# A change to a kernel

A Trainium2 kernel in raw Bass. Each change is traced through the code before it is run; then its result is given, and at the end why.

## The inputs

From the reference program:

~~~python
D_MODEL = 1024
BATCH = 1
SEQ = 1024
DEPTH = 1
GLA_HEADS = 4
GLA_DK = 64
GLA_DV = 128
GLA_RANK = 16
GLA_GATE_TEMP = 16.0
GLA_CHUNK = 64
GLA_WIDTH = GLA_HEADS * GLA_DV
DIFF_HEADS = 4
DIFF_DH = 64
DIFF_DV = 2 * DIFF_DH
DIFF_WIDTH = DIFF_HEADS * DIFF_DV
Q_BLOCK = 128
MIX_WIDTH = GLA_WIDTH + DIFF_WIDTH
REL_BUCKETS = 32
REL_MAX_DIST = 128
D_FF = 2816
CONV_WIDTH = 3
N_MOD = 6
EPS = 1e-6
IN_SIZES = (
    GLA_HEADS * GLA_DK,
    GLA_HEADS * GLA_DK,
    GLA_WIDTH,
    GLA_WIDTH,
    GLA_RANK,
    GLA_RANK,
    DIFF_HEADS * 2 * DIFF_DH,
    DIFF_HEADS * 2 * DIFF_DH,
    DIFF_WIDTH,
)
IN_TOTAL = sum(IN_SIZES)
_first_inputs = first_inputs
_narrow_inputs = first_inputs
DEPTH_2 = 2
GRID_W = 64
CTX_LEN = 256
MIX_WIDTH_2 = D_MODEL
S5_WIDTH = (3 * MIX_WIDTH_2) // 4
FNET_WIDTH = MIX_WIDTH_2 - S5_WIDTH
S5_H = 16
S5_GROUPS = S5_WIDTH // S5_H
S5_P = 64
FNET_GROUPS = 4
FNET_GW = FNET_WIDTH // FNET_GROUPS
POOL_WIDTH = MIX_WIDTH_2 // 2
CONV_K = 3
def setup_inputs(seed=0):
    out = dict(first_inputs(seed))
    for name, value in second_inputs(seed + 1).items():
        if name != "x":
            out[name + "_2"] = value
    return out
def setup_inputs(seed=0):
    import zlib
    import numpy as np
    out = dict(_drawn_inputs(seed))
    spreads = {}
    factors = {'diff_lambda_q1': 30.656,
     'diff_lambda_q2': 8.0,
     'ctx_2': 64.0,
     'c_ctx_2': 64.0,
     'norm_g_2': 8.0,
     'ada_b_2': 3.869,
     's5_lam_re_2': 64.0,
     's5_lam_im_2': 37.728,
     's5_log_step_2': 58.92,
     's5_b_re_2': 49.072,
     's5_b_im_2': 43.24,
     's5_c_re_2': 53.624,
     's5_c_im_2': 50.536,
     's5_d_2': 7.824,
     's5_glu_w_2': 2.905,
     's5_glu_b_2': 42.532,
     'pool_scale_2': 41.186,
     'final_g_2': 8.005}
    for name, (base, spread) in spreads.items():
        noise = np.random.default_rng([zlib.crc32(name.encode()), seed]).standard_normal(out[name].shape)
        drawn = base * np.exp(spread * noise) if base else spread * noise
        out[name] = __import__('jax').numpy.asarray(drawn.astype(out[name].dtype))
    for name, factor in factors.items():
        out[name] = (out[name] * factor).astype(out[name].dtype)
    return out
~~~

## The kernel

This version passes the check below. Parts that the changes do not touch are left out, as marked.

~~~python
import numpy as np
import concourse.bass as bass
from concourse import mybir
from contextlib import ExitStack
F32 = mybir.dt.float32
F32R = mybir.dt.float32r
ACT = mybir.ActivationFunctionType
ALU = mybir.AluOpType
P = 128
D = 1024
L = 1024
KD = D // P
# ... lines 13 to 17 left out
DK = 64
# ... lines 19 to 28 left out
K5 = S5W // P
# ... lines 30 to 63 left out
def in_pairs(engine, n, body, after_first=lambda: None):
# ... lines 65 to 68 left out
    if n >= 4:
        with engine.Fori(1, n // 2) as turn:
# ... lines 71 to 82 left out
class Streams:
    def __init__(self, nc, ctx):
        self.staged = [ctx.enter_context(nc.sbuf_tensor(f"w_staged{s}", [P, D], F32)) for s in range(2)]
        self.hi = [ctx.enter_context(nc.sbuf_tensor(f"w_hi{s}", [P, D], F32R)) for s in range(2)]
        self.lo = [ctx.enter_context(nc.sbuf_tensor(f"w_lo{s}", [P, D], F32R)) for s in range(2)]
        self.loaded = [ctx.enter_context(nc.semaphore(f"w_loaded{s}")) for s in range(2)]
        self.hi_ready = ctx.enter_context(nc.semaphore("w_hi_ready"))
        self.split = ctx.enter_context(nc.semaphore("w_split"))
        self.done = ctx.enter_context(nc.semaphore("strip_done"))
        self.evacuated = ctx.enter_context(nc.semaphore("strip_evacuated"))
        self.loads = [0, 0]
        self.ready = 0
        self.late = False
        self.strips = 0
        self.taken = 0
def project(nc, st, name, weights, n, kb, rhs_hi, rhs_lo, tokens, evacuator, evacuate, store=None, before=(), beside=None, stats=None,
            after=None, ahead=(), tail=None, late=False, early=0, vector_low=False, warm=0):
    base, loads, taken, ready = st.strips, tuple(st.loads), st.taken, st.ready
    pieces = [(a, min(BANK, tokens - a)) for a in range(0, tokens, BANK)]
    banks = len(pieces)
    second_late = st.late
    units = [weights[i] for i in range(n)] + list(ahead)
    widths = [w.shape[-1] for w in units]
# ... lines 106 to 111 stand in the diff
            def load(i):
                if i >= 2:
                    sp.wait_ge(st.split, base + i - 1)
                sp.dma_start(st.staged[i % 2][:, 0:widths[i]], units[i]).then_inc(st.loaded[i % 2], 16)
            def begin():
                if beside is not None:
                    beside.first(sp)
                for b in before:
                    b.sync(sp)
                    if b is lead:
                        for i in range(ready, ready + early):
                            load(i)
                if beside is not None:
                    beside.sync(sp)
            def put(i):
                if store.back is not None and i:
                    take_back(i - 1)
                sp.wait_ge(st.evacuated, taken + i + 1)
                sp.dma_start(store.to(i), store.places[i % 2][:, 0:tokens]).then_inc(store.stored[i % 2], 16)
            def take_back(i):
                sp.wait_ge(store.stored[i % 2], 16 * (i // 2) + 16)
                store.back(sp, i)
            if ready:
                begin()
            for i in range(ready + early, len(units)):
                load(i)
                if i == 1:
                    begin()
                if store is not None and 2 <= i < n:
                    put(i - 2)
            if store is not None:
# ... lines 143 to 149 stand in the diff
                engine.wait_ge(store.stored[i % 2], 16 * (i // 2))
            evacuate(i, i % 2, ps[i % 2][:, 0:tokens]).then_inc(st.evacuated, 1)
        @block.scalar
        def _(act):
# ... lines 154 to 164 left out
            def settle(i):
                if evacuator == "scalar":
                    take_out(act, i)
                if stats is not None:
# ... lines 169 to 172 left out
            for b in before:
                if b is lead and second_late:
# ... lines 175 to 177 left out
            for i in range(2, n):
                high(i)
                if beside is not None:
                    beside.scalar(act, i)
                settle(i - 2)
            for i in range(n, n + 2):
                if stats is not None and i == n + 1:
# ... lines 185 to 195 stand in the diff
                for b in before:
                    b.gpsimd(pool)
            if second_late:
                pool.wait_ge(st.split, base + 2)
            for i in () if vector_low else range(ready, len(units) - (late or stats is not None) if len(ahead) else n):
# ... lines 201 to 206 left out
                if beside is not None:
                    beside.gpsimd(pool, i)
        @block.vector
        def _(dve):
# ... lines 211 to 216 left out
            for b in before:
                if b is lead and second_late:
# ... lines 219 to 221 left out
                if b is lead and beside is not None:
# ... lines 223 to 233 left out
            for i in range(n):
                if stats is not None and i == n - 1:
                    last_strip()
                    if beside is not None:
                        beside.vector(dve, i)
                    break
# ... lines 240 to 243 left out
                if beside is not None:
                    beside.vector(dve, i)
                if after is not None:
                    dve.wait_ge(st.evacuated, taken + i + 1)
                    after(dve, i)
                if stats is not None:
                    stats.adds(dve, [i])
        @block.tensor
        def _(pe):
            def products(i, k, pieces=pieces):
                for part, (w, r) in enumerate(((st.hi, rhs_hi), (st.hi, rhs_lo), (st.lo, rhs_hi))):
# ... lines 255 to 262 stand in the diff
            pe.wait_ge(st.split, base + 1)
            for k in range(kb + LAG):
                if k < kb:
                    lead.reached(pe, k)
                    if k == 0 and lead.halved:
                        pe.wait_ge(lead.nm.half_split, lead.half0 + 1)
                        products(0, 0, pieces[:1])
                    pe.wait_ge(lead.nm.split, lead.split0 + k + 1)
                    products(0, k, pieces[1:] if k == 0 and lead.halved else pieces)
                if k == LAG:
                    pe.wait_ge(st.split, base + 2)
                if k >= LAG:
                    products(1, k - LAG)
# ... lines 276 to 281 stand in the diff
                stats.last_sums(pe)
    st.strips += n
    st.taken += n
    st.ready = len(ahead)
    st.late = late
    st.loads = [loads[0] + 16 * ((n + 1) // 2), loads[1] + 16 * (n // 2)]
def odd_mixer(nc, g, st, rhs_hi, rhs_lo, odd, proj, before, ahead):
    S = 4
# ... lines 290 to 295 left out
    base, loads, taken = st.strips, tuple(st.loads), st.taken
# ... lines 297 to 300 left out
    with ExitStack() as ctx:
# ... lines 302 to 352 left out
        def _(pe):
            def products(i, k):
                for part, (w, r) in enumerate(((st.hi, rhs_hi), (st.hi, rhs_lo), (st.lo, rhs_hi))):
                    for a in range(0, L, BANK):
                        last = nc.tensor.matmul(ps[i % 2][:, a:a + BANK], w[i % 2][:, k * P:(k + 1) * P], r[:, k, a:a + BANK],
                                                start=(k == 0 and part == 0), stop=(k == KD - 1 and part == 2))
                if k == KD - 1:
                    last.then_inc(st.done, 1)
# ... lines 361 to 372 left out
            for k in range(KD + LAG):
# ... lines 374 to 378 left out
                elif k < KD:
                    pe.wait_ge(before.nm.split, before.split0 + k + 1)
                    products(0, k)
                if k >= LAG:
                    products(1, k - LAG)
            for i in range(2, n):
# ... lines 385 to 389 left out
                for k in range(KD):
                    products(i, k)
# ... lines 392 to 446 left out
    st.ready = len(ahead)
    st.late = True
# ... lines 449 to 458 stand in the diff
        self.squared = ctx.enter_context(nc.semaphore("norm_squared"))
        self.added = ctx.enter_context(nc.semaphore("norm_added"))
        self.summed = ctx.enter_context(nc.semaphore("norm_summed"))
        self.rooted = ctx.enter_context(nc.semaphore("norm_rooted"))
        self.inverted = ctx.enter_context(nc.semaphore("norm_inverted"))
# ... lines 464 to 500 left out
class InverseRms(Part):
    def __init__(self, nc, g, nm, ctx, name, x, kb, tokens, rstd=None, psum=None, squares=None, acc=None, cols=None, halved=False):
        self.nc, self.g, self.nm, self.x, self.kb = nc, g, nm, x, kb
        self.tiles = tokens // P
        self.sq = squares
        if squares is None:
            self.sq = [ctx.enter_context(nc.sbuf_tensor(f"sq_{name}{s}", [P, tokens], F32))[:, :] for s in range(2)]
        self.acc = acc
        if acc is None:
            self.acc = ctx.enter_context(nc.sbuf_tensor(f"acc_{name}", [P, tokens], F32))[:, :]
        self.rstd, self.in_sbuf, self.placed0 = rstd, rstd is not None, nm.n_placed
        nm.n_placed += self.in_sbuf
        if cols is None:
            cols = ctx.enter_context(nc.sbuf_tensor(f"rms_cols_{name}", [P, whole_lines(tokens // P)], F32))[:, 0:tokens // P]
        self.cols = cols
        if psum is None:
            psum = ctx.enter_context(nc.psum_tensor(f"ps_{name}", [P, -(-tokens // BANK) * BANK], F32))
        self.ps = psum
        if rstd is None:
            self.rstd = psum[:, 0:tokens]
        self.strips0, self.added0, self.n0, self.half0, self.halved = nm.n_strips, nm.n_added, nm.n_norms, nm.n_half_out, halved
        self.warm = halved
        nm.n_strips += kb
        nm.n_added += kb - halved
# ... lines 525 to 533 left out
    def last_squares(self, act, out):
        k = self.kb - 1
# ... lines 536 to 543 left out
    def adds(self, dve, ks=None):
        nc, nm = self.nc, self.nm
        for k in range(self.kb) if ks is None else ks:
# ... lines 547 to 552 left out
    def mean(self, dve, ps=None):
        dve.wait_ge(self.nm.summed, self.n0 + 1)
        self.nc.vector.tensor_scalar(self.cols[:, :], (self.ps if ps is None else ps)[:, 0:self.tiles], 1.0 / (self.kb * P), EPS,
# ... lines 556 to 564 left out
    def last_sums(self, pe):
        k = self.kb - 1
# ... lines 567 to 575 left out
    def sums(self, pe):
        pe.wait_ge(self.nm.added, self.added0 + self.kb)
# ... lines 578 to 589 left out
    def scalar(self, act):
        self.squares(act, range(self.kb))
# ... lines 592 to 600 left out
class ScaleSplit(Part):
    def __init__(self, nc, g, nm, ctx, name, x, kb, weight, scale, shift, hi, lo, rstd, t, halved=False):
        self.nc, self.g, self.nm, self.x, self.kb, self.t, self.rstd = nc, g, nm, x, kb, t, rstd
        self.gain = ctx.enter_context(nc.sbuf_tensor(f"gain_{name}", [P, whole_lines(kb)], F32))[:, 0:kb]
        self.weight, self.scale, self.shift, self.hi, self.lo = weight, scale, shift, hi, lo
        self.split0, self.gain0, self.scaled0 = nm.n_split, nm.n_gains, nm.n_scaled
        self.half0, self.halved = nm.n_half_split, halved
        self.half_scaled0 = nm.n_half_scaled
        nm.n_half_scaled += halved
        nm.n_half_split += halved
        nm.n_split += kb
        nm.n_gains += 1
        nm.n_scaled += kb
# ... lines 614 to 616 left out
    def apply(self, dve):
        nc, nm, t = self.nc, self.nm, self.t
        for k in range(self.kb + 1):
# ... lines 620 to 628 left out
            if k < self.kb:
# ... lines 630 to 640 left out
    def scalar(self, act):
# ... lines 642 to 646 left out
        for k in range(self.halved, self.kb):
            act.wait_ge(self.nm.scaled, self.scaled0 + k + 1)
            self.nc.scalar.activation(self.hi[:, k, :], self.t[k % 2], ACT.Identity, bias=self.shift[:, k:k + 1]).then_inc(self.nm.hi_ready, 1)
class RunningRms(InverseRms):
    def __init__(self, nc, g, nm, ctx, name, x, kb, tokens, psum, squares, cols=None):
        super().__init__(nc, g, nm, ctx, name, x, kb, tokens, None, psum, squares, squares[0], cols)
        self.warm = True
        nm.n_strips, nm.n_added = self.strips0, self.added0
        self.squared = ctx.enter_context(nc.semaphore(f"squared_{name}"))
        self.counted = ctx.enter_context(nc.semaphore(f"counted_{name}"))
# ... lines 657 to 660 left out
    def count(self, pe, k):
        pe.wait_ge(self.squared, k + 1)
        for j in range(self.tiles):
            last = self.nc.tensor.matmul(self.ps[:, j:j + 1], self.sq[k % len(self.sq)][:, j * P:(j + 1) * P], self.g.ones[:, 0:1],
                                         start=(k == 0 and j == 0), stop=(k == self.kb - 1 and j == self.tiles - 1))
        last.then_inc(self.counted if k < self.kb - 1 else self.nm.summed, 1)
class NormaliseSplit(Part):
    def __init__(self, nc, g, nm, ctx, name, x, kb, weight, scale, shift, hi, lo, rms, t, summed=False, inverted=False, also=None):
        self.nm, self.rms, self.summed, self.inverted, self.also = nm, rms, summed, inverted, also
        self.split = ScaleSplit(nc, g, nm, ctx, name, x, kb, weight, scale, shift, hi, lo, rms.rstd, t, rms.halved)
        self.kb, self.split0, self.half0 = kb, self.split.split0, self.split.half0
# ... lines 672 to 681 left out
    def scalar(self, act):
        if not self.summed:
            self.rms.squares(act, range(self.kb))
# ... lines 685 to 687 left out
    def tensor(self, pe):
# ... lines 689 to 691 left out
        if self.also is not None:
            self.also.wait(pe, 0)
    def reached(self, pe, k):
        if self.also is not None and k == self.kb // 2:
            self.also.wait(pe, 1)
class SplitParts(Part):
    def __init__(self, nc, nm, x, kb, hi, lo, halved=False):
        self.nc, self.nm, self.x, self.kb, self.hi, self.lo = nc, nm, x, kb, hi, lo
        self.split0, self.half0, self.halved = nm.n_split, nm.n_half_split, halved
        nm.n_half_split += halved
        nm.n_split += kb
# ... lines 703 to 723 left out
class LoadStrips(Part):
    def __init__(self, x, dram, loaded, scalar_reads=False):
        self.x, self.dram, self.loaded, self.scalar_reads = x, dram, loaded, scalar_reads
# ... lines 727 to 764 left out
class S5Parameters:
# ... lines 766 to 770 left out
    def __init__(self, nc, g, f, ctx, par):
        def tile(name, cols, dt=F32):
            return ctx.enter_context(nc.sbuf_tensor(name, [P, cols], dt))[:, :]
        self.nc, self.g, self.f, self.par = nc, g, f, par
        self.lam, work = tile("s5_lam", 3 * GROUPS), tile("s5_work", 12 * GROUPS)
        self.pw = tile("s5_pw", 2 * (CT + 1) * GROUPS)
        self.pa, self.pb = tile("s5_pa", CT * GROUPS), tile("s5_pb", CT * GROUPS)
        self.b_in, self.wide_tmp = tile("s5_b", 2 * GROUPS * SH), tile("s5_tmp", GROUPS * SH)
        self.bits = tile("s5_bits", GROUPS, mybir.dt.int32)
        self.lam_loaded = ctx.enter_context(nc.semaphore("s5_lam_loaded"))
        self.loaded = ctx.enter_context(nc.semaphore("s5_par_in_loaded"))
        self.by_dve = ctx.enter_context(nc.semaphore("s5_by_dve"))
        self.by_act = ctx.enter_context(nc.semaphore("s5_by_act"))
        self.by_pool = ctx.enter_context(nc.semaphore("s5_par_by_pool"))
        self.raised = ctx.enter_context(nc.semaphore("s5_raised"))
        self.factored = ctx.enter_context(nc.semaphore("s5_factored"))
        self.out = par_views(par)
        part = lambda t, i: t[:, i * GROUPS:(i + 1) * GROUPS]
        self.lam_re, self.lam_im, self.step = (part(self.lam, i) for i in range(3))
        (self.ar, self.ai, self.turns, self.sin, self.sin_h, self.mag, self.cos, self.f_re, self.f_im, self.den, self.t0,
         self.t1) = (part(work, i) for i in range(12))
        self.powers = self.pw.rearrange("p (k c g) -> p k c g", c=2, g=GROUPS)
        self.count = 0
# ... lines 794 to 797 left out
    def sync(self, sp):
        for to, name in ((self.b_in, "s5_b"), (self.par[:, 2 * GROUPS * SH:4 * GROUPS * SH], "s5_c")):
            sp.dma_start(to, self.g.dram[name]).then_inc(self.loaded, 16)
# ... lines 801 to 920 left out
    def place_inputs(self, pool, half):
# ... lines 922 to 928 left out
        to, x, y, op = (("bb_re", b_re, b_im, ALU.subtract), ("bb_im", b_im, b_re, ALU.add))[half]
        at = 3 + 3 * half
        pool.wait_ge(by_pool, at)
        v.tensor_tensor(out[to], x, wide(self.f_re), ALU.mult).then_inc(by_pool, 1)
        v.tensor_tensor(tmp, y, wide(self.f_im), ALU.mult).then_inc(by_pool, 1)
        pool.wait_ge(by_pool, at + 2)
        v.tensor_tensor(out[to], out[to], tmp, op).then_inc(by_pool, 1)
def front(nc, g, st, nm, lam, x_in, mixed, cond):
    PIECES = 4
    HALF = KD // 2 * BANK
    with ExitStack() as ctx:
# ... lines 940 to 950 left out
        row = [ctx.enter_context(nc.sbuf_tensor(f"ada_row{s}", [P, BANK], F32)) for s in range(PIECES)]
# ... lines 952 to 976 left out
        def _(act):
# ... lines 978 to 998 left out
            act.wait_ge(line.stored, 16)
# ... lines 1000 to 1006 left out
        def _(pe):
            pe.wait_ge(silu_ready, 1)
            def piece(i):
# ... lines 1010 to 1046 left out
def projections(nc, g, st, x_in, qk, fwd, mixed, kst_tok, decay, norm, hi, lo, cond, image_stored):
# ... lines 1048 to 1059 left out
    base, loads = st.strips, tuple(st.loads)
# ... lines 1061 to 1068 left out
    with ExitStack() as ctx:
# ... lines 1070 to 1083 left out
        stored = g.early("v_stored")
# ... lines 1085 to 1101 left out
        def _(sp):
            def piece(p):
# ... lines 1104 to 1173 left out
        def _(pe):
            def products(i, k):
                for part, (u, r) in enumerate(((st.hi, hi), (st.hi, lo), (st.lo, hi))):
                    for a in range(0, L, BANK):
                        last = nc.tensor.matmul(ps[i % 2][:, a:a + BANK], u[i % 2][:, k * P:(k + 1) * P], r[:, k, a:a + BANK],
                                                start=(k == 0 and part == 0), stop=(k == KD - 1 and part == 2))
                if k == KD - 1:
                    last.then_inc(st.done, 1)
# ... lines 1182 to 1206 left out
            def turn_tiles(j):
# ... lines 1208 to 1210 left out
                else:
                    pe.wait_ge(stored, j)
# ... lines 1213 to 1240 left out
        def _(dve):
# ... lines 1242 to 1305 left out
            for i in range(n):
                if i < N_IN:
                    place_strip(i)
                elif i > N_IN:
                    j = i - 1 - N_IN
                    dve.wait_ge(turned, j + 1)
                    nc.vector.tensor_copy(vtok[:, :, j, :], ps_v[:, :, :]).then_inc(stored, 1)
# ... lines 1313 to 1323 left out
            nc.vector.tensor_copy(vtok[:, :, 2 * HEADS - 1, :], ps_v[:, :, :]).then_inc(stored, 1)
    st.strips += n
    st.ready = 0
    st.loads = [loads[0] + 16 * ((n + 1) // 2), loads[1] + 16 * (n // 2)]
def gla_mixer(nc, g, mixed, kd, vtok, qk, fwd, kst_tok, decay, states):
# ... lines 1329 to 1332 left out
    with ExitStack() as ctx:
# ... lines 1334 to 1347 left out
        done = g.early("gla_done")
# ... lines 1349 to 1368 left out
        def _(sp):
            def back(to, at, n, loaded):
                sp.dma_start(to, g.dram["spill"][at:at + n].rearrange("n p t -> p n t")).then_inc(loaded, 16)
# ... lines 1372 to 1532 left out
class BiasLine:
    def __init__(self, nc, g, ctx, onehot, line):
        self.nc, self.g, self.onehot, self.line = nc, g, onehot, line
        self.table = ctx.enter_context(nc.sbuf_tensor("rel_table", [BUCKETS, HEADS], F32))
        self.loaded = g.early("bias_loaded")
        self.looked_up = g.early("bias_looked_up")
        self.copied = g.early("bias_copied")
        self.stored = g.early("bias_line_stored")
    def load(self, act):
        act.dma_start(self.table[:, :], self.g.dram["rel_table"]).then_inc(self.loaded, 16)
        act.dma_start(self.onehot, self.g.dram["onehot"]).then_inc(self.loaded, 16)
# ... lines 1544 to 1552 left out
    def store(self, act):
        act.wait_ge(self.copied, LINE // BANK)
        act.dma_start(self.g.dram["line"], self.line).then_inc(self.stored, 16)
def bias_image(g, engine, image_stored, piece):
    t, h = piece // HEADS, piece % HEADS
    rows = bass.AP(tensor=g.dram["line"].tensor, offset=h * LINE + L - P - t * P, ap=[[LINE, 1], [1, P], [1, L]])
    engine.dma_start(g.dram["bias"][h:h + 1, t * P:(t + 1) * P, :], rows).then_inc(image_stored, 16)
def diff_lambda(nc, g, lam, ctx):
# ... lines 1561 to 1566 left out
    def load(act):
        act.dma_start(rows[:, :, :].rearrange("p a d -> p (a d)"), g.dram["lambda"].to_broadcast([P, 4 * DK])).then_inc(loaded, 16)
# ... lines 1569 to 1583 left out
class Positions(Part):
    def __init__(self, nc, g, ctx, room):
        self.nc, self.g = nc, g
        self.row, self.part, self.step = room[:, 0, :].bitcast(mybir.dt.int32), room[:, 1, :].bitcast(mybir.dt.int32), room[:, 2:4, :]
        self.loaded = g.early("pos_loaded")
        self.by_dve = g.early("pos_by_dve")
# ... lines 1590 to 1610 left out
def general_bias(nc, g, image_stored):
# ... lines 1612 to 1614 left out
    with ExitStack() as ctx:
# ... lines 1616 to 1626 left out
        stored = g.early("general_stored")
        block = ctx.enter_context(nc.Block())
        @block.sync
        def _(sp):
            uneven = sp.value_load(g.uneven[0:1, 0:1], min_val=0, max_val=1)
            with sp.If(uneven > 0):
# ... lines 1633 to 1637 left out
                for t in range(TT):
                    sp.wait_ge(by_dve, (t + 1) * C)
                    sp.dma_start(g.dram["bias"][:, t * P:(t + 1) * P, :].rearrange("h p k -> p h k"), bias[:, :, :]).then_inc(stored, 16)
                sp.wait_ge(stored, 16 * TT)
        @block.vector
        def _(dve):
            v = nc.vector
            uneven = dve.value_load(g.uneven[0:1, 0:1], min_val=0, max_val=1)
            with dve.If(uneven > 0):
# ... lines 1647 to 1661 left out
                for t in range(TT):
                    at = t * C
                    if t:
                        dve.wait_ge(by_dve, at)
                        dve.wait_ge(stored, 16 * t)
# ... lines 1667 to 1680 left out
def diff_attention(nc, g, st, mixed, kd, vtok, lam, image_stored):
    N = HEADS * TT
    base, loads = st.strips, tuple(st.loads)
    with ExitStack() as ctx:
# ... lines 1685 to 1717 left out
        def score_bank(n, i, piece):
            return piece + (2 + n % 2 if i else 0)
# ... lines 1720 to 1745 left out
        def _(pe):
            def scores(n):
                h = n // TT
                pe.wait_ge(q_ready, n + 1)
                for half in range(2):
                    if n:
                        pe.wait_ge(biased, 2 * n - 1 + half)
                    for i in range(2):
                        row, piece = slice(DK * i, DK * i + DK), half ^ (i * n % 2)
                        at = piece * BANK
                        last = nc.tensor.matmul(ps_s[:, score_bank(n, i, piece), :], qs[n % 2][row, :], kd[row, h, at:at + BANK],
# ... lines 1757 to 1869 left out
    st.ready = 2
class ChunksBack:
    def __init__(self, nc, g, ctx, u, norm, spilled, most, last):
        self.nc, self.g, self.u, self.norm, self.spilled, self.most, self.last = nc, g, u, norm, spilled, most, last
    def load(self, sp, i):
        if i == 0:
            sp.wait_ge(self.spilled, 16)
            sp.wait_ge(self.norm.nm.scaled, self.norm.split.scaled0 + KD)
        n = P // SH
# ... lines 1879 to 1884 stand in the diff
        pe.wait_ge(self.last, 16 * CT)
class StepMatrices:
    N = GROUPS // MB
    OPS = 12
    def __init__(self, nc, g, ctx, room, par):
        def tile(name, shape):
            return ctx.enter_context(nc.sbuf_tensor(name, shape, F32))
        self.nc, self.g = nc, g
        self.of = par_views(par)
        self.bp = tile("s5_bp", [P, 2, MB, CT, SH])
        self.cp = room[:, 0:2 * MB * SLOTS * SH].rearrange("p (c i e h) -> p c i e h", c=2, i=MB, h=SH)
        self.bt, self.taps = tile("s5_bt", [P, 2, MB, P]), tile("s5_taps", [SH, MB, 2 * CT - 1, SH])
        self.skip, self.tmp = tile("s5_skip", [SH, GROUPS, SH]), tile("s5_mat_tmp", [P, MB * SLOTS * SH])
        self.skipped = ctx.enter_context(nc.semaphore("s5_skipped"))
        self.by_pool = ctx.enter_context(nc.semaphore("s5_by_pool"))
        self.turned = ctx.enter_context(nc.semaphore("s5_turned"))
        self.tapped = ctx.enter_context(nc.semaphore("s5_tapped"))
        self.bt_out = ctx.enter_context(nc.semaphore("s5_bt_out"))
        self.taken = ctx.enter_context(nc.semaphore("s5_taken"))
        self.cp_stored = ctx.enter_context(nc.semaphore("s5_cp_stored"))
        self.bt_stored = ctx.enter_context(nc.semaphore("s5_bt_stored"))
        self.taps_stored = ctx.enter_context(nc.semaphore("s5_taps_stored"))
# ... lines 1907 to 1993 left out
class SecondAda:
# ... lines 1995 to 1999 left out
    def __init__(self, nc, g, ctx, cond, w):
        self.nc, self.g, self.cond = nc, g, cond
        self.w = w
        self.acc = [ctx.enter_context(nc.sbuf_tensor(f"ada2_acc{s}", [P, 2, BANK], F32)) for s in range(2)]
        self.loaded = [ctx.enter_context(nc.semaphore(f"ada2_loaded{s}")) for s in range(2)]
        self.weighted = ctx.enter_context(nc.semaphore("ada2_weighted"))
        self.summed = ctx.enter_context(nc.semaphore("ada2_summed"))
        self.modulated = ctx.enter_context(nc.semaphore("ada2_modulated"))
# ... lines 2008 to 2013 left out
    def load(self, sp, q):
        if q >= 2:
            sp.wait_ge(self.weighted, self.ops(q - 1))
        sp.dma_start(self.w[q % 2], self.g.dram["w_ada"][self.FIRST + q // 4, :, (q % 4) * self.WIDE:(q % 4 + 1) * self.WIDE]
                     ).then_inc(self.loaded[q % 2], 16)
# ... lines 2019 to 2051 left out
def gated_ffn(nc, g, st, x, hi, lo, ps_dn, before, t_gate, t_val, a_hi, a_lo, mats, ada, ahead, ps_up, context, into):
    base, loads = st.strips, tuple(st.loads)
# ... lines 2054 to 2065 left out
    def pieces(j):
        ready = lambda j: ada.finished(min(3 * (j - 1) + 1, ada.QUARTERS) - 1) if j >= 1 else 0
        return range(ready(j - 1), ready(j))
    with ExitStack() as ctx:
# ... lines 2070 to 2083 left out
        def _(sp):
            ada.load(sp, 0)
            ada.load(sp, 1)
            for i in range(2, n + 2):
                sp.wait_ge(st.split, base + i - 1)
                sp.dma_start(st.staged[i % 2][:, :], units[i]).then_inc(st.loaded[i % 2], 16)
                if 6 <= i < ada.QUARTERS + 4:
                    ada.load(sp, i - 4)
# ... lines 2092 to 2099 left out
                if i == gate_unit(context.SUMS - 1):
                    sp.wait_ge(ada.weighted, ada.ops(ada.QUARTERS))
                    context.load(sp)
# ... lines 2103 to 2122 left out
        def _(pe):
# ... lines 2124 to 2179 left out
            for j in range(1, KF):
# ... lines 2181 to 2184 left out
                if len(pieces(j - 1)):
                    pe.wait_ge(ada.modulated, ada.mods(pieces(j - 1)[-1] + 1))
# ... lines 2187 to 2322 left out
    st.ready = len(ahead)
    st.loads = [loads[0] + 16 * (n // 2), loads[1] + 16 * (n // 2)]
class IntoBlockTwo:
    BY_POOL = KD // 2
    def __init__(self, nc, g, ctx, x, first, second, sq, spilled):
        self.nc, self.g, self.x, self.first, self.second, self.sq, self.spilled = nc, g, x, first, second, sq, spilled
        self.scaled = ctx.enter_context(nc.semaphore("x2_scaled"))
        self.by_pool = ctx.enter_context(nc.semaphore("x2_coded_by_pool"))
        self.by_dve = ctx.enter_context(nc.semaphore("x2_coded_by_dve"))
        self.row = sq[0][0:1, :]
        self.in_row = ctx.enter_context(nc.semaphore("x2_in_row"))
        self.row_by_act = ctx.enter_context(nc.semaphore("x2_row_by_act"))
        self.row_by_dve = ctx.enter_context(nc.semaphore("x2_row_by_dve"))
        self.squared = ctx.enter_context(nc.semaphore("x2_squared"))
    def add_code(self, engine, k):
# ... lines 2338 to 2341 left out
        return engine.tensor_tensor(grid, grid, code, ALU.add)
    def coded(self, engine, k):
        if k < self.BY_POOL:
            engine.wait_ge(self.by_pool, k + 1)
        else:
            engine.wait_ge(self.by_dve, k - self.BY_POOL + 1)
# ... lines 2348 to 2390 left out
class ContextNorm:
    SUMS, APPLY = KF - 3, KF - 2
    def __init__(self, nc, g, ctx, xc, room, weight, scale, shift):
        self.nc, self.g, self.xc, self.weight, self.scale, self.shift = nc, g, xc, weight, scale, shift
        self.sq = [r.rearrange("p c n -> p (c n)").rearrange("p (k t) -> p k t", t=LC) for r in room]
        self.cols = ctx.enter_context(nc.sbuf_tensor("context_cols", [P, LC // P], F32))
        self.gain = ctx.enter_context(nc.sbuf_tensor("context_gain", [P, KD], F32))
        self.loaded = ctx.enter_context(nc.semaphore("context_loaded"))
        self.squared = ctx.enter_context(nc.semaphore("context_squared"))
        self.added = ctx.enter_context(nc.semaphore("context_added"))
        self.summed = ctx.enter_context(nc.semaphore("context_summed"))
        self.inverted = ctx.enter_context(nc.semaphore("context_inverted"))
        self.rooted = ctx.enter_context(nc.semaphore("context_rooted"))
        self.spread = ctx.enter_context(nc.semaphore("context_spread"))
        self.scaled = ctx.enter_context(nc.semaphore("context_scaled"))
    def load(self, sp):
        sp.dma_start(self.xc, self.g.dram["ctx"].rearrange("(k p) t -> p k t", p=P)).then_inc(self.loaded, 16)
# ... lines 2408 to 2448 left out
class SplitContext(Part):
    def __init__(self, nc, ctx, xc, hi, lo):
        self.nc, self.xc, self.hi, self.lo = nc, xc, hi, lo
        self.high = ctx.enter_context(nc.semaphore("context_high"))
        self.low = ctx.enter_context(nc.semaphore("context_low"))
# ... lines 2454 to 2467 left out
def load_bt(nc, g, engine, b, room, loaded):
    return engine.dma_start(room, g.dram["bt"].rearrange("b k p n -> (b k) p n")[bass.ds(b, 1), :, :]
                            .rearrange("a p (r n) -> p (a r) n", n=LC)).then_inc(loaded, 16)
def scan_and_outputs(nc, g, f, st, u, hist, hi, lo, over_hi, over_lo, back, bt_loaded):
    N, UP = GROUPS // GB, GROUPS // MB
    S = 2
    n = S + KD
    base, loads, taken = st.strips, tuple(st.loads), st.taken
# ... lines 2476 to 2492 left out
    yf = [free_hi[:, r, :] for r in (2, 6)]
# ... lines 2494 to 2515 left out
    with ExitStack() as ctx:
# ... lines 2517 to 2523 left out
        updated = ctx.enter_context(nc.semaphore("s5_updated"))
# ... lines 2525 to 2533 left out
        folded = ctx.enter_context(nc.semaphore("fnet_folded"))
        y_stored = ctx.enter_context(nc.semaphore("fnet_stored"))
        loaded = [ctx.enter_context(nc.semaphore(f"s5_out_loaded{s}")) for s in range(ROOMS)]
        gathered = [ctx.enter_context(nc.semaphore(f"s5_gathered_{d}")) for d in ("fwd", "bwd")]
        done = ctx.enter_context(nc.semaphore("s5_out_done"))
        gelued = ctx.enter_context(nc.semaphore("s5_gelued"))
        stored = [ctx.enter_context(nc.semaphore(f"s5_out_stored{s}")) for s in range(2)]
# ... lines 2541 to 2545 left out
        block = ctx.enter_context(nc.Block())
        @block.sync
# ... lines 2548 to 2554 stand in the diff
            def put(j, s):
                sp.wait_ge(st.evacuated, taken + j + (S + 1))
# ... lines 2557 to 2576 left out
            def load(b):
                s = b % ROOMS
                sp.dma_start(cp_room[s], g.dram["cp"][b].rearrange("p c i n -> p (c i n)").rearrange("p (r t) -> p r t", t=cp_room[s].shape[-1])
                             ).then_inc(loaded[s], 16)
                sp.dma_start(tap_room[s], g.dram["toeplitz"][b].rearrange("p i n -> p (i n)").rearrange("p (r t) -> p r t", t=tap_room[s].shape[-1])
                             ).then_inc(loaded[s], 16)
            load(0)
            load(1)
            for s in range(2):
                sp.wait_ge(z_stored[s], 16 * (KD // 2))
# ... lines 2587 to 2598 stand in the diff
        @block.gpsimd
        def _(pool):
            pool.wait_ge(st.done, base + n)
# ... lines 2602 to 2609 left out
        def _(pe):
# ... lines 2611 to 2620 left out
            back.wait_most(pe)
            for b in range(UP):
                q, k = b % slots, b % 2
                if (b + 1) * MB > (K5 - 1) * (P // SH) >= b * MB:
                    back.wait_last(pe)
# ... lines 2626 to 2702 left out
        def _(act):
# ... lines 2704 to 2706 left out
                nc.scalar.copy(st.hi[s][:, 0:width], st.staged[s][:, 0:width]).then_inc(st.hi_ready, 1)
            def forward(b, k, turn, first):
                act.wait_ge(updated, b + 1)
# ... lines 2710 to 2715 stand in the diff
                nc.scalar.copy(u_f[:, i * PER:(i + 1) * PER, :], ps_b[:, i, :].rearrange("p (a t) -> p a t", t=LC)).then_inc(st.evacuated, 1)
            def gate(j, s, turn, first):
                act.wait_ge(st.done, j + (base + S + 1))
# ... lines 2719 to 2736 left out
            def gelu(b, s, turn, first):
                act.wait_ge(done, b + 1)
                if not first:
                    act.wait_ge(stored[s], turn * 16)
                nc.scalar.activation(y[s].rearrange("p i c -> p (i c)"), ps_b[:, s, 0:GB * NLAT], ACT.Gelu_apprx_tanh).then_inc(gelued, 1)
            def put(b, s):
                act.wait_ge(gelued, b + 1)
                act.dma_start(g.dram["y"][:, bass.ds(b * GB, GB), :], y[s]).then_inc(stored[s], 16)
# ... lines 2745 to 2751 left out
            act.wait_ge(stepped, SCANNED)
            in_pairs(act, N, batch)
            gelu(N - 1, (N - 1) % 2, (N - 1) // 2, False)
# ... lines 2755 to 2760 stand in the diff
                for c in range(2):
                    from_ps = half(upper, c, k)
# ... lines 2763 to 2797 left out
            def fold(i):
                even, odd = ps_y[:, i, 1:HALF], odd_part[:, i, :]
                nc.vector.tensor_tensor(yf[i][:, 1:HALF], even, odd, ALU.add).then_inc(folded, 1)
                nc.vector.tensor_tensor(yf[i][:, HALF + 1:L][:, ::-1], even, odd, ALU.subtract).then_inc(folded, 1)
                nc.vector.tensor_copy(yf[i][:, 0:HALF + 1:HALF], ps_y[:, i, 0:L:L - 1]).then_inc(folded, 1)
# ... lines 2803 to 2810 left out
    st.ready = 2
    st.taken += n
    st.loads = [loads[0] + 16 * (n // 2), loads[1] + 16 * (n // 2)]
class LoadGelu(Part):
    def __init__(self, nc, g, nm, ctx, ya, hi, lo):
        self.nc, self.g, self.nm, self.ya, self.hi, self.lo = nc, g, nm, ya, hi, lo
        self.loaded = [ctx.enter_context(nc.semaphore(f"ya_loaded{k}")) for k in range(K5)]
        self.split0, self.half0, self.halved = nm.n_split, nm.n_half_split, True
        nm.n_half_split += 1
        nm.n_split += K5
# ... lines 2821 to 2824 left out
    def sync(self, sp):
        chunks = self.g.dram["y"].rearrange("p g c -> (p g c)").rearrange("(t k p c) -> k p t c", t=CT, p=P, c=NLAT)
        for k in range(K5):
            sp.dma_start(self.ya[:, k, :].rearrange("p (t c) -> p t c", t=CT), chunks[k]).then_inc(self.loaded[k], 16)
    def scalar(self, act):
        for k in range(K5):
# ... lines 2831 to 2837 left out
    def vector(self, dve):
# ... lines 2839 to 2842 left out
        for k in range(1, K5):
            dve.wait_ge(self.nm.hi_ready, self.split0 + k + 1)
            self.low(k, slice(0, NLAT)).then_inc(self.nm.split, 1)
def store_output(nc, g, x, rms):
    with ExitStack() as ctx:
        scaled = ctx.enter_context(nc.semaphore("out_scaled"))
        stored = ctx.enter_context(nc.semaphore("out_stored"))
# ... lines 2850 to 2865 left out
        def _(sp):
            for k in range(KD):
                sp.wait_ge(scaled, k + 1)
                sp.dma_start(g.dram["out"][k * P:(k + 1) * P, :], x[:, k, :]).then_inc(stored, 16)
            sp.wait_ge(stored, 16 * KD)
class Tiles:
    pass
def build(nc, dram, stop=None):
    g, f = Tiles(), Tiles()
    g.dram = dram
    whole = ExitStack()
    with whole:
        def tile(ctx, name, shape, dt=F32, side="left"):
            return ctx.enter_context(nc.sbuf_tensor(name, shape, dt, side=side))
        def semaphore(name):
            return whole.enter_context(nc.semaphore(name))
# ... lines 2882 to 2891 left out
        x_spilled, z_loaded, yf_loaded = semaphore("x_spilled"), semaphore("z_loaded"), semaphore("yf_loaded")
        u_most, u_last = semaphore("s5_u_loaded"), semaphore("s5_u_last_loaded")
# ... lines 2894 to 2921 left out
        st = Streams(nc, whole)
        st.g = g
# ... lines 2924 to 2992 left out
        with ExitStack() as ctx:
            parts = ctx.enter_context(ExitStack())
            hi, lo = tile(parts, "e_hi", [P, KD, LS], F32R), tile(parts, "e_lo", [P, KD, LS], F32R)
            with ExitStack() as inner:
                def chunked(i, s, ps):
                    return nc.vector.tensor_copy(to_u.places[s][:, :].rearrange("p (j c) -> p j c", j=CT),
# ... lines 2999 to 3002 left out
                back = ChunksBack(nc, g, inner, u, latents, x_spilled, u_most, u_last)
                rooms = bt_rooms(lo[:, :, 0:LC].bitcast(F32), hi[:, :, 0:LC].bitcast(F32))
                def first_matrices(act):
# ... lines 3006 to 3012 stand in the diff
            hist = tile(scanning, "s5_hist", [P, NC5 + 1, 2, GROUPS], side="right")
            parts.close()
            over_hi, over_lo = tile(ctx, "over_hi", [P, KD, LS]), tile(ctx, "over_lo", [P, KD, LS])
            scan_and_outputs(nc, g, f, st, u, hist, hi, lo, over_hi, over_lo, back, bt_loaded)
# ... lines 3017 to 3020 left out
        with ExitStack() as ctx:
            ya, sig = tile(ctx, "ya", [P, K5, L]), tile(ctx, "glu", [P, K5, L])
            yf = tile(ctx, "y_fnet", [P, KD - K5, L])
            loads = (LoadStrips(x[:, :, :], g.dram["z"].rearrange("k p t -> (k p) t"), z_loaded),
                     LoadStrips(yf[:, :, :], g.dram["yf"].rearrange("k p t -> (k p) t"), yf_loaded))
            hi, lo = tile(ctx, "ya_hi", [P, K5, L], F32R), tile(ctx, "ya_lo", [P, K5, L], F32R)
# ... lines 3027 to 3036 left out
            class GateInputs:
# ... lines 3038 to 3047 left out
                def vector(self, dve, i):
                    if i < 0:
                        return
                    if i == 0:
                        for part in loads:
                            part.vector(dve)
                        for q in range(K5, KD):
                            nc.vector.tensor_tensor(y[:, q, :], x[:, q, :], yf[:, q - K5, :], ALU.mult)
# ... lines 3056 to 3058 left out
            project(nc, st, "glu", g.dram["w_glu"], K5, K5, hi, lo, L, "scalar", gate, before=(gelu, SigmoidTable()), beside=GateInputs(), after=mix,
# ... lines 3060 to 3173 left out
SCRATCH = {"line": (HEADS, LINE), "bias": (HEADS, L, L), "bt": (GROUPS // GB, GB // MB, P, 2 * MB * P), "cp": (GROUPS // GB, P, 2, GB, P),
           "taps": (SH, GROUPS, (2 * CT - 1) * SH), "u": (S5W, CT, NC5), "y": (P, GROUPS, NLAT), "z": (KD, P, L),
           "yf": (KD - K5, P, L), "x2": (D, L)}
def program(nc, arrays, stop=None):
    dram = {n: nc.dram_tensor(f"in_{n}", v.shape, mybir.dt.int32 if v.dtype == np.int32 else F32, kind="ExternalInput").ap() for n, v in arrays.items()}
# ... lines 3179 to 3189 left out
~~~

## The check

Each version is built for the chip and then run in the instruction-level simulator with its race detector on. The run must end, and the outputs must be finite and agree with the reference within bounds. A version can fail by a data race, a semaphore race, a deadlock, NaN or inf, wrong values, a read of memory that it has not written, or a refusal by the build. The simulator fills memory that was never written with NaN and refuses most reads of bytes that still belong to an earlier tile. The race detector takes semaphore waits and drains, with what follows from them, as order. Queue order serves between TensorE's matmuls and transposes, except in the row-tile case below; on another engine it does not order a compute instruction's write after an earlier compute instruction's read, whatever the distance. It also counts as data races, when nothing orders them, two engines on one PSUM bank and 32-partition quadrant, reads included; two matmuls from different row tiles of one tiling mode into one bank and quadrant; and two Pool instructions in which different Q7 cores both read or both write the same 16 partitions, the cores being counted from each operand's start partition. A wait on an engine's compute instruction covers its earlier compute instructions. Most reads of SBUF or PSUM bytes last written under another tensor's name are refused, padding included.

## Change 1, to the kernel above

~~~diff
--- before.py
+++ after.py
@@ -106,6 +106,8 @@
     lead = [b for b in before if b.split0 is not None][0]
     with ExitStack() as ctx:
         ps = [ctx.enter_context(nc.psum_tensor(f"ps_{name}{s}", [P, banks * BANK], F32)) for s in range(2)]
+        if tail is not None:
+            first_piece = ctx.enter_context(nc.semaphore(f"first_piece_{name}"))
         block = ctx.enter_context(nc.Block())
         @block.sync
         def _(sp):
@@ -143,7 +145,8 @@
                 put(n - 2)
                 put(n - 1)
                 for s in range(2):
-                    sp.wait_ge(store.stored[s], 16 * ((n + 1 - s) // 2))
+                    if not (store.left_open and s == (n - 1) % 2):
+                        sp.wait_ge(store.stored[s], 16 * ((n + 1 - s) // 2))
         def take_out(engine, i):
             engine.wait_ge(st.done, base + i + 1)
             if store is not None and i >= 2:
@@ -185,11 +188,11 @@
                     settle_last()
                     break
                 settle(i - 2)
+                if tail is not None and i == n + 1:
+                    act.wait_ge(first_piece, 1)
+                    tail(act)
                 if i < len(units) - late:
                     high(i)
-            if tail is not None:
-                act.wait_ge(st.done, base + n)
-                tail(act)
         @block.gpsimd
         def _(pool):
             if ready:
@@ -255,8 +258,9 @@
                     for a, m in pieces:
                         last = nc.tensor.matmul(ps[i % 2][:, a:a + m], w[i % 2][:, k * P:(k + 1) * P], r[:, k, a:a + m],
                                                 start=(k == 0 and part == 0), stop=(k == kb - 1 and part == 2))
-                if k == kb - 1:
+                if k == kb - 1 and pieces[-1][0] + pieces[-1][1] == tokens and (len(pieces) > 1 or tail is None):
                     last.then_inc(st.done, 1)
+                return last
             for b in before:
                 b.tensor(pe)
             keep_warm(nc, st.g, ps[0][:, 0:2 * P], warm)
@@ -276,6 +280,14 @@
             for i in range(2, n):
                 pe.wait_ge(st.split, base + i + 1)
                 pe.wait_ge(st.evacuated, taken + i - 1)
+                if tail is not None and i == n - 1:
+                    for piece in pieces:
+                        for k in range(kb):
+                            last = products(i, k, [piece])
+                        if piece is pieces[0]:
+                            last.then_inc(first_piece, 1)
+                    last.then_inc(st.done, 1)
+                    break
                 for k in range(kb):
                     products(i, k)
             if stats is not None:
@@ -449,10 +461,10 @@
     st.taken += FIRST_Z
     st.loads = [loads[0] + 16 * (n // 2), loads[1] + 16 * (n // 2)]
 class Store:
-    def __init__(self, nc, ctx, name, tokens, to, back=None):
+    def __init__(self, nc, ctx, name, tokens, to, back=None, left_open=None):
         self.places = [ctx.enter_context(nc.sbuf_tensor(f"{name}_place{s}", [P, tokens], F32)) for s in range(2)]
-        self.stored = [ctx.enter_context(nc.semaphore(f"{name}_stored{s}")) for s in range(2)]
-        self.to, self.back = to, back
+        self.stored = [(left_open or ctx).enter_context(nc.semaphore(f"{name}_stored{s}")) for s in range(2)]
+        self.to, self.back, self.left_open = to, back, left_open is not None
 class Norms:
     def __init__(self, nc, ctx):
         self.gained = ctx.enter_context(nc.semaphore("norm_gained"))
@@ -1879,6 +1891,11 @@
         rows = self.g.dram["u"][i * P:(i + 1) * P, :, :]
         for j in range(CT):
             sp.dma_start(self.u[j * SH:(j + 1) * SH, i * n:(i + 1) * n, :], rows[:, j, :].rearrange("(g h) c -> h g c", h=SH)).then_inc(self.most if i < K5 - 1 else self.last, 16)
+    def wait_stored(self, engine):
+        engine.wait_ge(self.stored, 16 * (K5 // 2))
+    def load_last(self, sp):
+        self.wait_stored(sp)
+        self.load(sp, K5 - 1)
     def wait_most(self, pe):
         pe.wait_ge(self.most, 16 * CT * (K5 - 1))
     def wait_last(self, pe):
@@ -2548,7 +2565,7 @@
         def _(sp):
             def weights(i, s):
                 sp.dma_start(st.staged[s][:, :], g.dram["w_fz"][i]).then_inc(st.loaded[s], 16)
-            back.load(sp, K5 - 1)
+            back.load_last(sp)
             for b in range(slots, UP):
                 sp.wait_ge(updated, b - (slots - 1))
                 load_bt(nc, g, sp, b, room[b % slots], bt_loaded[b % slots])
@@ -2587,12 +2604,11 @@
             sp.wait_ge(by_pe, FNET_IN)
             load(2)
             for b in range(ROOMS, N):
-                if b == 5:
-                    for i in range(S):
-                        sp.wait_ge(folded, 3 * (i + 1))
-                        sp.dma_start(g.dram["yf"][i], yf[i]).then_inc(y_stored, 16)
                 sp.wait_ge(done, b - ROOMS + 1)
                 load(b)
+            for i in range(S):
+                sp.wait_ge(folded, 3 * (i + 1))
+                sp.dma_start(g.dram["yf"][i], yf[i]).then_inc(y_stored, 16)
             for s in range(2):
                 sp.wait_ge(stored[s], 16 * (N // 2))
             sp.wait_ge(y_stored, 16 * S)
@@ -2710,6 +2726,7 @@
                 for c in range(2):
                     last = nc.scalar.copy(place(lower, 1, NC5, c, b), half(lower, c, k))
                 last.then_inc(low_placed, 1)
+            back.wait_stored(act)
             in_pairs(act, UP, forward)
             for i in range(S):
                 high(i + S, i, 0)
@@ -2755,6 +2772,7 @@
             put(N - 1, (N - 1) % 2)
         @block.vector
         def _(dve):
+            back.wait_stored(dve)
             nc.vector.memset(hist[:, 0, :, :], 0.0).then_inc(stepped, 1)
             def backward(b, k, turn, first):
                 dve.wait_ge(updated, b + 1)
@@ -3006,7 +3024,8 @@
                     for b, room in enumerate(rooms):
                         load_bt(nc, g, act, b, room, bt_loaded[b])
                 to_u = Store(nc, inner, "u", LS, lambda i: g.dram["u"][bass.ds(i * P, P), :, :].rearrange("p j c -> p (j c)"),
-                             back.load)
+                             back.load, left_open=ctx)
+                back.stored = to_u.stored[(K5 - 1) % 2]
                 project(nc, st, "u", g.dram["w_u"], K5, KD, hi, lo, LS, "vector", chunked, to_u,
                         before=(context, latents), ahead=[g.dram["w_fz"][i] for i in range(2)], tail=first_matrices, warm=7)
             entering.close()
~~~

### Trace

1. Hunks in order.
 - `project`: adds semaphore `first_piece_{name}` when `tail` is given.
 - `project` sync: the final wait on `store.stored[s]` is skipped for `s == (n - 1) % 2` when `left_open`.
 - `project` scalar: `tail(act)` moves into the loop at `i == n + 1`, behind `first_piece >= 1` and before `high(n + 1)`.
 - `products`: conditional increment of `st.done`, and it returns `last`.
 - PE: the last strip runs piece by piece.
 - `Store`: semaphores may live in another stack.
 - `ChunksBack`: `wait_stored`, `load_last`.
 - `scan_and_outputs`: sync uses `load_last`, the `yf` stores move behind the room loop, and ACT and DVE gain `wait_stored`.
 - `build`: `left_open=ctx`, `back.stored` set.

2. Increment counts of `st.done` in the "u" call. `K5 = 768 / 128 = 6`, so n = 6 and kb = KD = 8. `tokens = LS`. The definition of LS is left out, but strips of L = 1024 tokens and a context of 256 sit in it, which gives pieces (0,512), (512,512), (1024,256) at 1280. Strips 0 to 4 call `products(i, k)` with all pieces: at k = 7, 1024 + 256 == 1280 and `len(pieces) > 1`, so each makes one increment. Strip 5 calls with one piece. For the first, 512 != 1280. For the last, the end matches but `len` is 1 and `tail` is not None, so nothing is added inside. Then `last.then_inc(st.done, 1)` gives one. The total is 6, which matches `st.strips += n`. `first_piece` gets exactly one, from the last matmul of piece 0 (k = 7, part 2), and no instruction carries two increments.

3. Calls without a tail. `len(pieces) > 1 or tail is None` is true, and the full piece list always ends at `tokens`. The halved start calls `products(0, 0, pieces[:1])` and `pieces[1:]` at k = 0, while kb - 1 is larger in the printed norms. One increment per strip remains.

4. Does the reordered last strip accumulate correctly? Each piece is one 512-column bank of `ps[1]`, with `start` at k = 0, part 0 and `stop` at k = 7, part 2. The PSUM page says a first matmul clears bits for its own bank and quadrants only. Piece 0 finishes its bank before piece 1 starts another, so no group clears another. The buffer was free by `pe.wait_ge(st.evacuated, taken + i - 1)`, i.e. taken + 4, covering strip 3, the previous user of `ps[1]`. DVE takes `ps[1]` only at `st.done >= base + 6`, which now follows the last piece. No PE write meets a DVE read of a bank.

5. Does the early tail overwrite operands still being read? `bt_rooms` gets `lo[:, :, 0:LC]` and `hi[:, :, 0:LC]`, columns 0 to 255. Piece 0 covers columns 0 to 511 for all 8 values of k. Pieces 1 and 2 read `r[:, k, 512:...]` only. PE matmuls complete in program order, as the Trainium skill states for TensorE, so the increment covers strips 0 to 4 and every part of piece 0. Earlier writers of those columns and the reads that make `lo` there were waited for by PE through `also.wait`, and reach ACT through `first_piece`. The bytes written by `load_bt` and those read by the remaining 48 × 2 = ... count corrected: 2 pieces × 8 × 3 = 48 matmuls are disjoint. The interior of `bt_rooms` is left out, but it is handed views that end at LC.

6. Can ACT block the chain that feeds `first_piece`? PE needs `split base + 6`, from `high(5)`, issued in `range(2, n)`. It also needs evacuation of strip 3, which DVE does. At i = 6 ACT does `high(6)`, needing strip 4's completion; at i = 7 it waits for piece 0 of strip 5, issues DMAs, then does `high(7)`. SP's `load(7)` needs `split base + 6`, already given by then. No cycle. Whether another call with a tail exists, with stats or with n = 2, stands in left-out lines.

7. Store counts. With n = 6, `stored[1]` gets strips 1, 3, 5: 48. `stored[0]` gets 0, 2, 4: 48. `wait_stored` asks `16 * (K5 // 2) = 48` on `stored[(K5 - 1) % 2] = stored[1]`. Only the full count of all three DMAs meets it. The same slot's next DMA is issued only after DVE waited for the previous one in `take_out`, so increments are ordered. The s = 0 wait stays at 48.

8. DRAM order of `u`. `take_back(i - 1)` runs in `put(i)` for i = 1 to 5, so loads 0 to 4 are issued in the project; load 4 waits `stored[0] >= 48`. Load 5 reads rows 640 to 767, written by the store on `stored[1]`; `load_last` waits 48 before `self.load(sp, K5 - 1)`. `self.stored` is assigned before `project`. PE's `wait_last` still expects 16 * CT from that load.

9. The open DMA reads `u_place1`, a tile of `inner`, freed before `scan_and_outputs`. Who may write those bytes early?
 - SP: its first DMA is behind `back.load_last(sp)`, and later `load_bt`, `weights`, `load` follow on the same engine.
 - DVE: `back.wait_stored(dve)` stands before the first memset of `hist`.
 - ACT: `back.wait_stored(act)` stands before `in_pairs(act, UP, forward)`; lines 2704 to 2706 open the helper `high`, whose first call shown is after it.
 - Pool: its first instruction is `pool.wait_ge(st.done, base + n)` with n = 10, reachable only after PE has used results of DVE and ACT that follow their waits.
 - PE writes PSUM only.
 Nothing is allocated and written between the two blocks in the printed lines, since `parts.close()` only frees and the `tile` calls only allocate. The in-flight read thus ends before any reuse.

10. Lifetime of the semaphores. They go into `ctx`, which outlives the scan, so they are not released before the waits at its start. Two more live semaphores there is a small growth; the total cannot be formed.

11. The moved `yf` stores. Removed with the block at b == 5: `folded >= 3` and `folded >= 6`. Both now stand after the last `load(b)`. `fold` makes three increments per i, so values agree. SP's loop needs only `done`, the batch matmuls; does `done` need the stores? In printed lines no other engine waits for `y_stored`; only `sp.wait_ge(y_stored, 16 * S)` at the end. A hidden reuse of `yf[i]`, rows 2 and 6 of `free_hi`, may have had a `y_stored` wait before as well; such a wait could now stall `done`, but the lines are left out and show none. The later block reads `g.dram["yf"]` after that final wait.

12. Weighing. Operands stay legal: semaphores, matmuls with ≤512 columns, the same DMAs. The riskiest access is the DMA read of `u_place1` left in flight after its tile is freed; `back.wait_stored(dve)` and its siblings on ACT and SP close it. Next is the early `load_bt` into columns 0 to 255, closed by `last.then_inc(first_piece, 1)` after all k of piece 0. The remaining doubt is in left-out users of `y_stored` and of the freed bytes. The forecast is a pass.

Verdict before the run: it passes the check (chance of passing: 82 in 100).

### Result

The version passed the check. It also gave the right result on a Trainium2 chip.

## Why change 1 passed

A near version failed with a data race:

~~~text
RaceCondition: Single-core race (core 0)
WRITE(s5_hist) without proper synchronization with prior op READ(u_place1) that updates u_stored1 to 48, but this WRITE only waited on u_stored1 >= 32 since its last clear or decrement (8 increments before that are not counted). The prior op is SDMA packets on HWDGE queue of SP (qSPDynamicHW) engines 0,1,2,3,4,5,6,7,8,9,10,11,12,13,14,15 (#477 on engine 0).
[cut]
~~~

From that version to this one:

~~~diff
--- before.py
+++ after.py
@@ -1892,6 +1892,8 @@
         for j in range(CT):
             sp.dma_start(self.u[j * SH:(j + 1) * SH, i * n:(i + 1) * n, :], rows[:, j, :].rearrange("(g h) c -> h g c", h=SH)).then_inc(self.most if i < K5 - 1 else self.last, 16)
+    def wait_stored(self, engine):
+        engine.wait_ge(self.stored, 16 * (K5 // 2))
     def load_last(self, sp):
-        sp.wait_ge(self.stored, 16 * (K5 // 2))
+        self.wait_stored(sp)
         self.load(sp, K5 - 1)
     def wait_most(self, pe):
@@ -2725,4 +2727,5 @@
                     last = nc.scalar.copy(place(lower, 1, NC5, c, b), half(lower, c, k))
                 last.then_inc(low_placed, 1)
+            back.wait_stored(act)
             in_pairs(act, UP, forward)
             for i in range(S):
@@ -2770,4 +2773,5 @@
         @block.vector
         def _(dve):
+            back.wait_stored(dve)
             nc.vector.memset(hist[:, 0, :, :], 0.0).then_inc(stepped, 1)
             def backward(b, k, turn, first):
~~~

The fragile place is the store left open on `u_stored1`. With K5 = 6, strips 1, 3 and 5 go through `places[1]`, so its store DMAs raise the semaphore to 48. `project` no longer waits for the last of them, and the next block may reuse the bytes of `u_place1`, which belonged to `inner`, while that DMA still reads them.

The near version made only SP wait for 48, in `load_last`. DVE had waited for strip 5 only through `engine.wait_ge(store.stored[i % 2], 16 * (i // 2))`, which is 32, and then wrote `hist`. The message says just that: a write of `s5_hist` knew `u_stored1 >= 32`, while the read of `u_place1` updates it to 48. The writer is a `forward` copy of ACT or a `backward` copy of DVE into `hist`; no engine is named for the write.

Here `back.wait_stored(dve)` stands before DVE's `memset` of `hist[:, 0, :, :]` and its `backward` copies, and `back.wait_stored(act)` before ACT's `forward` copies. SP keeps its wait. The deciding rule: only the full semaphore count shows that a DMA is finished, as the message and the DMA page have it, and a wait on SP does not by itself order DVE or ACT.

The trace in hindsight. The forecast was right. Step 9 decided it: it went engine by engine through the block that reuses the freed bytes and named the waits on SP, DVE and ACT. Step 7 supplied the count, 3 × 16 = 48. Step 2 took LS = 1280 from left-out lines; steps 5 and 6 rested on the unseen `bt_rooms` and `high`, and steps 9 and 11 on unseen allocations and users. The pass settles, for the simulator, the doubts over a hidden wait on `y_stored` and over another writer of the freed bytes; the correct chip run is consistent with both.

To carry over. When the final wait on a store DMA is dropped and its source tile is freed, list every engine that writes the reused bytes in the next block, and check that each waits for the DMA's full semaphore count or for something that follows such a wait; a wait on the engine that issues the next load is not enough by itself.
